# A change to a kernel

A Trainium2 kernel in raw Bass. Each change is traced through the code before it is run; then its result is given, and at the end why.

## The inputs

From the reference program:

~~~python
D_MODEL = 1024
BATCH = 1
SEQ = 256
DEPTH = 2
A_HEADS = 8
A_HEAD_DIM = 64
A_WIDTH = A_HEADS * A_HEAD_DIM
DILATED_PATTERNS = ((128, 1), (512, 4), (2048, 16))
A_HALF_STEPS = 64
A_BLOCK = 64
REL_BUCKETS = 32
REL_MAX_DISTANCE = 1024
B_HEADS = 4
B_KEY_DIM = 128
B_VAL_DIM = 256
B_K_WIDTH = B_HEADS * B_KEY_DIM
B_V_WIDTH = B_HEADS * B_VAL_DIM
B_GATE_RANK = 16
B_GATE_NORMALIZER = 16.0
C_HEADS = 12
C_HEAD_DIM = 128
C_WIDTH = C_HEADS * C_HEAD_DIM
MIX_WIDTH = A_WIDTH + B_V_WIDTH
AB_IN_WIDTH = 3 * A_WIDTH + 2 * B_K_WIDTH + B_V_WIDTH + 2 * B_GATE_RANK + MIX_WIDTH
C_IN_WIDTH = 5 * C_WIDTH
CHUNK = 32
N_EVEN = (DEPTH + 1) // 2
N_ODD = DEPTH // 2
NORM_EPS = 1e-5
DEEPNORM_ALPHA = (2 * DEPTH) ** 0.25
DEEPNORM_BETA = (8 * DEPTH) ** -0.25
DN_HEADS = 8
DN_DK = 64
DN_DV = 64
DN_CHUNK = 64
CONV_W = 4
DN_QKV = DN_HEADS * (2 * DN_DK + DN_DV)
NSA_HEADS = 8
NSA_GROUPS = 2
NSA_HPG = NSA_HEADS // NSA_GROUPS
NSA_DH = 64
CMP_LEN = 32
CMP_STRIDE = 16
SEL_LEN = 64
def setup_inputs(seed=0):
    out = dict(first_inputs(seed))
    for name, value in second_inputs(seed + 1).items():
        if name != "x":
            out[name + "_2"] = value
    return out
def setup_inputs(seed=0):
    import zlib
    import numpy as np
    out = dict(_drawn_inputs(seed))
    spreads = {}
    factors = {'gla_gate_up': 2.699,
     'gla_gate_bias': 4.956,
     'gla_norm': 7.85,
     'hgrn_lower_bounds': 8.0,
     'hgrn_norm': 8.0,
     'rel_bias': 8.0,
     'b_ada_2': 3.366,
     'norm_mix_2': 2.7,
     'dn_norm_2': 6.5,
     'cmp_pos_2': 7.676,
     'q_norm_2': 8.0,
     'k_norm_2': 8.0,
     'norm_ffn_2': 4.588}
    for name, (base, spread) in spreads.items():
        noise = np.random.default_rng([zlib.crc32(name.encode()), seed]).standard_normal(out[name].shape)
        drawn = base * np.exp(spread * noise) if base else spread * noise
        out[name] = jnp.asarray(drawn.astype(out[name].dtype))
    for name, factor in factors.items():
        out[name] = (out[name] * factor).astype(out[name].dtype)
    return out
~~~

## The kernel

This version passes the check below. Parts that the changes do not touch are left out, as marked.

~~~python
from contextlib import ExitStack
import numpy as np
import concourse.bass as bass
from concourse import mybir
F32 = mybir.dt.float32
I32 = mybir.dt.int32
U8 = mybir.dt.uint8
U32 = mybir.dt.uint32
ALU = mybir.AluOpType
ACT = mybir.ActivationFunctionType
AX = mybir.AxisListType
P = 128
S = 256
NT = S // P
D = 1024
KC = D // P
DEPTH = 2
A_HEADS, A_DIM = 8, 64
# ... lines 19 to 31 left out
DIST = 2 * S
# ... lines 33 to 41 left out
FFN = 3584
N_EXP = 8
GROUPS = FFN // 512
SLOTS = 7
MIX_SLOTS = 4
SLOT = 4096
# ... lines 48 to 55 left out
C_BEFORE, C_ONE, C_SLOT = C_BLK + P, C_BLK + 2 * P, C_BLK + 3 * P
# ... lines 57 to 102 left out
def network(nc, I, const_f, const_m, const_hot, const_times, out, upto=9):
    ctx = ExitStack()
    with ctx:
        def sb(name, shape, dt=F32):
            return ctx.enter_context(nc.sbuf_tensor(name, shape, dt))
        sems = {}
        def sem(name):
            if name not in sems:
                sems[name] = ctx.enter_context(nc.semaphore(name))
            return sems[name]
        X = sb("X", [P, NT, D])
        HT = sb("HT", [P, KC, S])
        RING = sb("RING", [P, SLOTS * SLOT])
        PROJ = sb("PROJ", [P, 5120])
        MODB = sb("MODB", [P, 3 * D])
# ... lines 118 to 124 stand in the diff
        router_w = sb("router_w", [P, KC, N_EXP])
        PSA = ctx.enter_context(nc.psum_tensor("PSA", [P, 2, 1024], F32))
        PSB = ctx.enter_context(nc.psum_tensor("PSB", [P, 4, 512], F32))
        SCR = RING[:, MIX_SLOTS * SLOT:SLOTS * SLOT]
# ... lines 129 to 131 left out
        squares = SCR[:, 11776:12032]
        lr_w = SCR[:, 12032:12288].rearrange("p (k n) -> p k n", k=KC)
        bias_dram = nc.dram_tensor("bias_by_distance", [A_HEADS, DIST], F32, kind="Internal")
        ident = CF[:, C_ID:C_ID + P]
# ... lines 136 to 142 stand in the diff
        gate_bias = keep(8)
        lower = keep(24).rearrange("p (l h) -> p l h", l=2)
        lb = keep(12)
        omlb = keep(12)
        items = []
        def item(src, slot=None):
            n = len(items)
            mixer = [i for i in items if i[1] < MIX_SLOTS]
            if slot is None:
                slot = (mixer[-1][1] + 1) % MIX_SLOTS if mixer else 0
# ... lines 153 to 155 left out
        def columns(w, c0, n, slot=None):
            return item(w[:, c0:c0 + n].rearrange("(k p) n -> p k n", p=P), slot)
        def rows(w, r0, slot=None):
            return item(w[r0:r0 + 512, :].rearrange("(k p) n -> p k n", p=P), slot)
        def view(n):
            src, slot, _, _ = items[n]
            p, a, b = src.shape
            return RING[0:p, slot * SLOT:slot * SLOT + a * b].rearrange("p (a b) -> p a b", a=a)
# ... lines 164 to 170 left out
        L2 = []
        for l in range(DEPTH):
            w_in, ada = I["w_in_2"][l], I["w_ada_2"][l]
            L2.append(dict(
# ... lines 175 to 179 left out
                cmp=item(I["w_cmp1_2"][l].rearrange("k (l d) e -> d (k l) e", d=NSA_D)),
                mg=[columns(w_in, 3368 + 512 * j, 512) for j in range(4)],
                oa=rows(I["w_oa_2"][l], 0),
                ob=rows(I["w_ob_2"][l], 0),
                out=[rows(I["w_out_2"][l], 512 * j) for j in range(2)],
                ada_f=[columns(ada, 512 * j, 512) for j in range(6, 12)],
# ... lines 186 to 196 stand in the diff
            return len(row_list) - 1
        R_GLA = row(I["gla_norm"][0:1, :])
        R_LN = [[row(I["ln_gain"][0:1, :]), row(I["ln_bias"][0:1, :])]]
        R_HGRN = [row(I["hgrn_norm"][0:1, 512 * g:512 * g + 512]) for g in range(3)]
        R_LN.append([row(I["ln_gain"][1:2, :]), row(I["ln_bias"][1:2, :])])
# ... lines 202 to 212 left out
        def phase(eng, name):
            k = phases.setdefault(eng, 0) + 1
            phases[eng] = k
            eng.drain().then_inc(sem("phase"), 1)
            eng.wait_ge(sem("phase"), 3 * k)
        def wait_item(pe, n):
            pe.wait_ge(sem(f"slot_loaded{items[n][1]}"), 16 * (items[n][3] + 1))
# ... lines 220 to 224 left out
        def project_tokens(pe, n, cols=512):
# ... lines 226 to 229 left out
            W = view(n)
# ... lines 231 to 234 left out
            mm.then_inc(sem("item_used"), 1)
        def project_features(pe, n):
# ... lines 237 to 240 left out
            W = view(n)
# ... lines 242 to 245 left out
            mm.then_inc(sem("item_used"), 1)
        def take(act, n, dst, func=ACT.Copy, scale=1.0, cols=512, tokens=True):
            k = pair_of("act")
            act.wait_ge(sem("item_used"), n + 1)
            src = PSA[:, k % 2, :].rearrange("p (a b) -> p a b", a=2 if tokens else 4)[:, :, 0:cols]
            act.activation(dst, src, func, scale=scale).then_inc(sem("pair_taken"), 1)
        def skip_pairs(eng, n):
            pairs[eng] = pairs.get(eng, 0) + n
        turns = {}
        def pe_turn(pe, src, n_chunks, name):
            for g in range(n_chunks // 2):
# ... lines 257 to 264 left out
                mm.then_inc(sem("turned"), 1)
        def take_turned(eng, dst, n_chunks):
            for g in range(n_chunks // 2):
                k = turns.setdefault("take", 0)
                turns["take"] = k + 1
                eng.wait_ge(sem("turned"), k + 1)
# ... lines 271 to 443 left out
        def update(c, V):
            at = 512 * (c % 2) + V * (c // 4)
# ... lines 446 to 514 left out
        def pe_out(pe, its, YT):
            for n, it in enumerate(its):
                wait_item(pe, it)
                W = view(it)
# ... lines 519 to 524 left out
                mm.then_inc(sem("item_used"), 1)
        def dve_layer_norm(dve, its, layer):
            dve.wait_ge(sem("item_used"), its[-1] + 1)
# ... lines 528 to 630 left out
        def act_first(act):
            act.dma_start(CF[:, :], const_f).then_inc(sem("tables"), 16)
            act.dma_start(PROJ[:, 0:M_BYTES], const_m).then_inc(sem("masks_loaded"), 16)
            for dst, src in ((hot_sb, const_hot), (rel_sb[:, :], I["rel_bias"]), (times_sb, const_times)):
                act.dma_start(dst, src).then_inc(sem("bias_tables"), 16)
# ... lines 636 to 647 left out
            act.activation(lrT[:, :, :], PSB[0:16, 0:2, 0:S], ACT.Copy).then_inc(sem("lr_taken"), 1)
# ... lines 649 to 664 left out
        def dve_first(dve):
# ... lines 666 to 678 left out
            for t in range(NT):
                for par in range(2):
                    rs = att_rs[:, t * A_HEADS + par:(t + 1) * A_HEADS:2]
                    dst = Y3[:, t, 0:512].rearrange("p (h o e) -> p h o e", o=2, e=64)[:, :, par, :]
# ... lines 683 to 712 left out
        def pool_first(pool):
            for n, src in enumerate(row_list):
                if n >= 2:
                    pool.wait_ge(sem("row_used"), n - 1)
                pool.dma_start(row_at(n), src.broadcast_to([P, src.shape[1]])).then_inc(sem(f"row_loaded{n % 2}"), 16)
# ... lines 718 to 720 left out
        def pe_second(pe):
            pe_turn(pe, X, KC, "x")
            pe.wait_ge(sem("turned_taken"), KC + MC // 2)
# ... lines 724 to 733 left out
            pe.wait_ge(sem("turned_taken"), KC + MC)
# ... lines 735 to 796 left out
        def need(eng, name):
            k = asked.get((eng, name), 0) + 1
            asked[eng, name] = k
            eng.wait_ge(sem(name), k)
# ... lines 801 to 825 left out
        sums2 = [keep(16) for _ in range(2)]
        cw = keep(16)
        logits = keep(16).rearrange("p (t e) -> p t e", t=NT)
        top8 = keep(16).rearrange("p (t e) -> p t e", t=NT)
        top_i = keep(16).rearrange("p (t e) -> p t e", t=NT)
# ... lines 831 to 839 stand in the diff
        state_sb = sb("state_sb", [P, 4, DN_D])
        CB = HT[:, :, 0:P]
        H2 = PROJ[:, 0:2 * D].rearrange("p (t f) -> p t f", t=NT)
# ... lines 843 to 885 left out
        YM2 = SCR[:, 5120:7168].rearrange("p (t f) -> p t f", t=NT)
        YMT = SCR[:, 7168:9216].rearrange("p (c t) -> p c t", c=8)
        ACC = PROJ[:, 2 * D:4 * D].rearrange("p (t f) -> p t f", t=NT)
# ... lines 889 to 899 stand in the diff
            for n in its:
                wait_item(dve, n)
                W = view(n)
                dve.tensor_scalar(W[:, 0, :], W[:, 0, :], cT[:, 0:1], None, ALU.mult)
# ... lines 904 to 907 left out
        def pe_ada(pe, its):
            need(pe, "c_spread")
            for m in range(3):
# ... lines 911 to 913 left out
                for hf in range(2):
                    n = its[2 * m + hf]
                    wait_item(pe, n)
                    W = view(n)
# ... lines 918 to 921 left out
                    pe.matmul(PSA[:, k % 2, 512 * hf:512 * hf + 512], ONES, W[:, 0, :], start=False, stop=True)\
                        .then_inc(sem("item_used"), 1)
            need(pe, "h_ready")
            pe_turn(pe, H2, KC, "h")
            pe.wait_ge(sem("turned_taken"), turns["pe"])
        def act_ada(act, its):
# ... lines 928 to 932 left out
            for m in range(3):
                k = pair_of("act")
                act.wait_ge(sem("item_used"), its[2 * m + 1] + 1)
                act.activation(MODB[:, D * m:D * m + D], PSA[:, k % 2, :], ACT.Copy).then_inc(sem("pair_taken"), 1)
        def dve_ada(dve, its, rws):
            dve.memset(ONES, 1.0)
            dve.tensor_copy(CB, cT.unsqueeze(2).broadcast_to([P, KC, P])).then_inc(sem("c_spread"), 1)
# ... lines 940 to 958 left out
            dve.tensor_tensor(H2, H2, m0.unsqueeze(1).broadcast_to([P, NT, D]), ALU.add).then_inc(sem("h_ready"), 1)
# ... lines 960 to 964 left out
        def dve_positions(dve):
            dve.tensor_copy(pos_f, pos_i.bitcast(I32))
            dve.drain()
            ang, turn = SCR[:, 4096:4192].rearrange("p (g f) -> p g f", g=3), SCR[:, 4192:4384].rearrange("p (k g f) -> p k g f", k=2, g=3)
# ... lines 969 to 973 left out
            for k in range(2):
# ... lines 975 to 978 left out
                src = ang
                for part in two_pi:
                    dve.scalar_tensor_tensor(trig[k], turn[:, k], -part, src, ALU.mult, ALU.add)
                    dve.drain()
                    src = trig[k]
# ... lines 984 to 996 left out
        def pe_delta(pe, l):
            L = L2[l]
# ... lines 999 to 1008 left out
            for t in range(NT):
                for g in range(3):
# ... lines 1011 to 1015 left out
                    mm.then_inc(sem("turned"), 1)
# ... lines 1017 to 1093 left out
        def act_delta(act, l):
            L = L2[l]
# ... lines 1096 to 1163 left out
                    dve.wait_ge(sem("turned"), k + 1)
# ... lines 1165 to 1272 left out
        def pe_nsa(pe, l):
            L = L2[l]
# ... lines 1275 to 1287 left out
            W = view(L["cmp"])
# ... lines 1289 to 1297 left out
            mm.then_inc(sem("item_used"), 1)
            need(pe, "cmp_hidden")
            w2 = cmp_prm[:, l, 64:192].rearrange("p (k e) -> p k e", k=2)
# ... lines 1301 to 1348 left out
        def act_nsa(act, l):
            L = L2[l]
# ... lines 1351 to 1358 left out
            act.wait_ge(sem("item_used"), L["cmp"] + 1)
# ... lines 1360 to 1372 left out
            act.activation(KCT, PSB[:, 0, 0:30], ACT.Copy).then_inc(sem("kc_taken"), 1)
# ... lines 1374 to 1377 left out
            act.activation(PCT.rearrange("p t g q -> p (t g q)"), PSB[:, 2, :], ACT.Copy).then_inc(sem("cmp_ptaken"), 1)
# ... lines 1379 to 1382 left out
        def dve_nsa(dve, l):
# ... lines 1384 to 1453 left out
            dve.tensor_tensor(s3, s3, cmp_m.unsqueeze(2).broadcast_to([P, 16, 15]), ALU.subtract).then_inc(sem("cmp_scored"), 1)
# ... lines 1455 to 1465 left out
            gate = nsa_gate.rearrange("p t h k -> p (t h) k")
# ... lines 1467 to 1487 left out
        def pe_join(pe, l):
            L = L2[l]
            pe_turn(pe, OB, 4, "ob")
            for n, src in ((L["oa"], OAT), (L["ob"], OBT)):
                if src is OBT:
                    pe.wait_ge(sem("turned_taken"), turns["pe"])
# ... lines 1494 to 1497 left out
            pe.wait_ge(sem("turned_taken"), turns["pe"])
# ... lines 1499 to 1502 left out
        def dve_join(dve, l):
            L = L2[l]
            take_turned(dve, OBT, 4)
            ps = PSA[:, :, :]
            dve.wait_ge(sem("item_used"), L["oa"] + 1)
# ... lines 1508 to 1510 left out
            dve.wait_ge(sem("item_used"), L["ob"] + 1)
# ... lines 1512 to 1517 left out
            dve.wait_ge(sem("item_used"), L["out"][1] + 1)
# ... lines 1519 to 1541 left out
        def dve_router(dve):
# ... lines 1543 to 1553 left out
            place = CF[:, C_EXP:C_EXP + N_EXP]
            dve.drain()
            for t in range(NT):
                dve.tensor_scalar(chosen1, place, top8[:, t, 0:1], None, ALU.is_equal)
                dve.drain()
                dve.scalar_tensor_tensor(chosen[:, t, :], place, top8[:, t, 1:2], chosen1, ALU.is_equal, ALU.add)
                dve.drain()
            dve.drain().then_inc(sem("chosen"), 1)
            need(dve, "top_exp")
            dve.tensor_scalar(top_w[:, :, 0], top_w[:, :, 1], 1.0, None, ALU.add)
            dve.drain()
# ... lines 1565 to 1722 stand in the diff
            dve.drain()
            dve.tensor_tensor(X[:, :, :], X[:, :, :], ACC, ALU.add)
            phase(dve, "ffn done")
        PAIRS_BEFORE = 10 + 15
        def pe_block2(pe):
            for l in range(DEPTH):
                pe_ada(pe, L2[l]["ada"])
                pe_delta(pe, l)
                pe_nsa(pe, l)
                pe_join(pe, l)
# ... lines 1733 to 1751 stand in the diff
                act_ada(act, L2[l]["ada"])
                act_delta(act, l)
                act_nsa(act, l)
                act_join(act, l)
# ... lines 1756 to 1770 stand in the diff
            for l in range(DEPTH):
                dve_ada(dve, L2[l]["ada"][l:], R_MIX[l])
                dve_delta(dve, l)
                dve_nsa(dve, l)
                dve_join(dve, l)
# ... lines 1776 to 1794 stand in the diff
                  (up_w[:, :, :], I["gla_gate_up"][0].rearrange("d r n -> r d n"))]
        for d in range(2):
            consts.append((gate_bias[:, 4 * d:4 * d + 4], I["gla_gate_bias"][0, d].rearrange("(h p) -> p h", p=P)))
            consts.append((lower[:, d, :], I["hgrn_lower_bounds"][d].rearrange("(h p) -> p h", p=P)))
        N_CONST = len(consts)
        later = [(cT, I["c_2"][0].rearrange("(k p) -> p k", p=P)),
# ... lines 1801 to 1819 left out
        def _(sp):
            sp.dma_start(X[:, :, :], I["x"][0].rearrange("(t p) f -> p t f", p=P)).then_inc(sem("x_loaded"), 16)
            free = 0
# ... lines 1823 to 1850 stand in the diff
        @block.gpsimd
        def _(pool):
            for dst, src in consts:
                pool.dma_start(dst, src, allow_slow_non_contiguous=True).then_inc(sem("consts"), 16)
# ... lines 1855 to 1857 left out
            src = bass.AP(tensor=bias_dram, offset=1, ap=[[1, P], [DIST, A_HEADS], [1, 3 * P]])
            pool.dma_start(bias_t, src).then_inc(sem("bias_spread"), 16)
            pool.memset(pos_i.bitcast(I32), 0)
            pool.drain()
            for dst, src in later:
                pool.dma_start(dst, src, allow_slow_non_contiguous=True).then_inc(sem("later"), 16)
            pool_first(pool)
        @block.scalar
        def _(act):
# ... lines 1867 to 1870 left out
        def _(dve):
# ... lines 1872 to 1876 left out
        def _(pe):
# ... lines 1878 to 1893 left out
~~~

## The check

Each version is built for the chip and then run in the instruction-level simulator with its race detector on. The run must end, and the outputs must be finite and agree with the reference within bounds. A version can fail by a data race, a semaphore race, a deadlock, NaN or inf, wrong values, a read of memory that it has not written, or a refusal by the build. The simulator fills memory that was never written with NaN and refuses most reads of bytes that still belong to an earlier tile.

## Change 1, to the kernel above

~~~diff
--- before.py
+++ after.py
@@ -118,7 +118,7 @@
         ROW = sb("ROW", [P, 2 * D])
         CF = sb("CF", [P, C_FLOATS])
         CM = sb("CM", [P, M_BYTES], U8)
-        small = sb("small", [P, 1664])
+        small = sb("small", [P, 1792])
         norm_rows = sb("norm_rows", [P, DEPTH, 5, 64])
         cmp_prm = sb("cmp_prm", [NSA_D, DEPTH, 192])
         ab_w = sb("ab_w", [P, 2, KC, 16])
@@ -136,7 +136,7 @@
         at = [0]
         def keep(n):
             at[0] += n
-            assert at[0] <= 1664
+            assert at[0] <= 1792
             return small[:, at[0] - n:at[0]]
         stat = keep(64)
         stats6 = keep(24)
@@ -186,11 +186,20 @@
             ))
             if l == 0:
                 w1, w3, w2 = I["w1_dense_2"][0], I["w3_dense_2"][0], I["w2_dense_2"][0]
-            else:
-                w1, w3, w2 = I["w1_moe_2"][0, 0], I["w3_moe_2"][0, 0], I["w2_moe_2"][0, 0]
-            L2[l]["ffn"] = [(columns(w1, 512 * g, 512, (3 * g) % SLOTS), columns(w3, 512 * g, 512, (3 * g + 1) % SLOTS),
-                             rows(w2, 512 * g, (3 * g + 2) % SLOTS)) for g in range(GROUPS)]
-        PER_EXPERT = 3 * GROUPS
+                L2[l]["ffn"] = [(columns(w1, 512 * g, 512, (3 * g) % SLOTS), columns(w3, 512 * g, 512, (3 * g + 1) % SLOTS),
+                                 rows(w2, 512 * g, (3 * g + 2) % SLOTS)) for g in range(GROUPS)]
+        PAIRS_OF_EXPERTS = N_EXP // 2
+        CAP = (P, P // 2)
+        turn_items = []
+        for g in range(GROUPS):
+            for which in range(2):
+                turn_items += [(which, "gate", g), (which, "up", g)] + ([(which, "down", g - 1)] if g else [])
+        turn_items += [(which, "down", GROUPS - 1) for which in range(2)]
+        PER_TURN = len(turn_items)
+        turn_at = {what: j for j, what in enumerate(turn_items)}
+        STATIC = len(items)
+        slot_loads = [sum(1 for i in items if i[1] == slot) for slot in range(SLOTS)]
+        assert PER_TURN % SLOTS == 0
         row_list = []
         def row(src):
             row_list.append(src)
@@ -831,9 +840,14 @@
         top_w = keep(4).rearrange("p (t e) -> p t e", t=NT)
         chosen = keep(2 * N_EXP).rearrange("p (t e) -> p t e", t=NT)
         chosen1 = keep(N_EXP)
-        TURN_COLS = 2 * N_EXP + 1
-        t_weight = keep(NT * TURN_COLS).rearrange("p (t n) -> p t n", t=NT)
-        t_place = keep(NT * TURN_COLS).rearrange("p (t n) -> p t n", t=NT)
+        TURN_COLS = N_EXP + 1
+        t_weight = [keep(NT * TURN_COLS).rearrange("p (t n) -> p t n", t=NT) for _ in range(2)]
+        t_place = [keep(NT * TURN_COLS).rearrange("p (t n) -> p t n", t=NT) for _ in range(2)]
+        e_place = keep(NT * N_EXP).rearrange("p (t e) -> p t e", t=NT)
+        e_weight = keep(NT * N_EXP).rearrange("p (t e) -> p t e", t=NT)
+        by_rank = keep(2 * NT * N_EXP).rearrange("p (k t e) -> p k t e", k=2, t=NT)
+        rank_key, rank_sorted, rank_i, rank_f = keep(8), keep(8), keep(8), keep(8)
+        turns_l = keep(1)
         turns_f = keep(1)
         turns_i = keep(1)
         rms_x = keep(2)
@@ -889,11 +903,17 @@
         SILU = [PROJ[:, 4096 + S * b:4096 + S * b + S] for b in range(2)]
         HID = [PROJ[:, 4608 + S * b:4608 + S * b + S] for b in range(2)]
         EX = Y3.ap().rearrange("p t f -> p (t f)")
-        HTG = EX[:, 0:1024].rearrange("p (k s) -> p k s", k=KC)
-        YG = EX[:, 1024:2048]
-        SELT = EX[:, 2048:2304].rearrange("p (t q) -> p t q", t=NT)
-        SEL = EX[:, 2304:2560].rearrange("p (t q) -> p t q", t=NT)
-        SELW = EX[:, 2560:2816].rearrange("p (t q) -> p t q", t=NT)
+        FREE = HT.ap().rearrange("p k t -> p (k t)")
+        HTG = [EX[:, 0:1024].rearrange("p (k s) -> p k s", k=KC), EX[:, 1024:1536].rearrange("p (k s) -> p k s", k=KC)]
+        ACTED = [ROW[:, 0:512], ROW[:, 512:768]]
+        HIDT = [ROW[:, 1024:1536].rearrange("p (q s) -> p q s", q=4),
+                ROW[:, 1536:1792].rearrange("p (a b s) -> p a b s", a=2, b=2)]
+        YG = [MODB[:, 0:1024], MODB[:, 1024:1536]]
+        SEL = [FREE[:, 256 * k:256 * k + 256].rearrange("p (t q) -> p t q", t=NT) for k in range(2)]
+        SELW = [FREE[:, 512 + 256 * k:768 + 256 * k].rearrange("p (t q) -> p t q", t=NT) for k in range(2)]
+        SELT = FREE[:, 1024:1536].rearrange("p (k t q) -> p k t q", k=2, t=NT)
+        PERMUTE = FREE[:, 1536:1600].rearrange("p (r e) -> p r e", r=N_EXP)
+        PERMUTED = FREE[:, 1600:1664].rearrange("p (r e) -> p r e", r=N_EXP)
         ADA_SUMMED = 5
         ONES = HT[:, 0, P:2 * P]
         def dve_ada_sums(dve, its):
@@ -1565,158 +1585,283 @@
             dve.reciprocal(top_w[:, :, 0], top_w[:, :, 0])
             dve.drain()
             dve.tensor_tensor(top_w[:, :, 1], top_w[:, :, 1], top_w[:, :, 0], ALU.mult)
-            dve.memset(t_weight, 0.0)
-            dve.memset(t_place, -1e9)
-            dve.drain()
-            for t in range(NT):
-                w = t_weight[:, t, 0:N_EXP]
+            for k in range(2):
+                dve.memset(t_weight[k], 0.0)
+                dve.memset(t_place[k], -1e9)
+            dve.drain()
+            for t in range(NT):
+                w = e_weight[:, t, :]
                 dve.tensor_scalar(w, place, top8[:, t, 0:1], top_w[:, t, 0:1], ALU.is_equal, ALU.mult)
                 dve.tensor_scalar(chosen1, place, top8[:, t, 1:2], top_w[:, t, 1:2], ALU.is_equal, ALU.mult)
                 dve.drain()
                 dve.tensor_tensor(w, w, chosen1, ALU.add)
                 dve.drain()
             need(dve, "places")
-            dve.tensor_reduce(turns_f, PSB[:, 1, 16:24], AX.X, ALU.max)
-            for t in range(NT):
-                c1 = t_place[:, t, 0:N_EXP]
-                dve.scalar_tensor_tensor(c1, PSB[:, 1, 8 * t:8 * t + 8], 1e6, chosen[:, t, :], ALU.add, ALU.mult)
-                dve.drain()
-                dve.tensor_scalar(c1, c1, -1e6, None, ALU.add)
+            dve.scalar_tensor_tensor(rank_key, PSB[:, 1, 16:24], float(N_EXP), place, ALU.mult, ALU.subtract)
+            for t in range(NT):
+                dve.scalar_tensor_tensor(e_place[:, t, :], PSB[:, 1, 8 * t:8 * t + 8], 1e6, chosen[:, t, :], ALU.add, ALU.mult)
             dve.drain().then_inc(sem("places_taken"), 1)
-            dve.tensor_copy(t_weight[:, :, N_EXP:2 * N_EXP], t_weight[:, :, 0:N_EXP])
-            dve.tensor_scalar(t_place[:, :, N_EXP:2 * N_EXP], t_place[:, :, 0:N_EXP], float(-P), None, ALU.add)
-            dve.tensor_scalar(turns_f, turns_f, P + 0.5, float(N_EXP), ALU.is_gt, ALU.mult)
-            dve.drain()
-            dve.tensor_scalar(turns_f, turns_f, float(N_EXP), None, ALU.add)
+            dve.max(rank_sorted, rank_key)
+            dve.tensor_scalar(e_place, e_place, -1e6, None, ALU.add)
+            dve.drain()
+            dve.max_index(rank_i.bitcast(U32), rank_sorted, rank_key)
+            dve.tensor_scalar(turns_f, rank_sorted[:, 0:1], N_EXP * CAP[0] + 0.5, float(PAIRS_OF_EXPERTS), ALU.is_gt, ALU.mult)
+            dve.tensor_scalar(turns_l, rank_sorted[:, 4:5], N_EXP * CAP[1] + 0.5, float(PAIRS_OF_EXPERTS), ALU.is_gt, ALU.mult)
+            dve.drain()
+            dve.tensor_tensor(turns_f, turns_f, turns_l, ALU.max)
+            dve.tensor_copy(rank_f, rank_i.bitcast(U32))
+            dve.drain()
+            dve.tensor_scalar(turns_f, turns_f, float(PAIRS_OF_EXPERTS), None, ALU.add)
+            dve.tensor_tensor(PERMUTE, place.unsqueeze(1).broadcast_to([P, N_EXP, N_EXP]),
+                              rank_f.unsqueeze(2).broadcast_to([P, N_EXP, N_EXP]), ALU.is_equal)
             dve.drain()
             dve.tensor_copy(turns_i.bitcast(I32), turns_f)
+            dve.drain().then_inc(sem("turns"), 1)
+            for k, src in enumerate((e_place, e_weight)):
+                for t in range(NT):
+                    dve.tensor_tensor(PERMUTED, PERMUTE, src[:, t, :].unsqueeze(1).broadcast_to([P, N_EXP, N_EXP]), ALU.mult)
+                    dve.drain()
+                    dve.tensor_reduce(by_rank[:, k, t, :], PERMUTED, AX.X, ALU.add)
+                    dve.drain()
+            for which in range(2):
+                ranks = slice(0, 4) if which == 0 else slice(7, 3, -1)
+                dve.tensor_copy(t_place[which][:, :, 0:4], by_rank[:, 0, :, ranks])
+                dve.tensor_scalar(t_place[which][:, :, 4:8], by_rank[:, 0, :, ranks], float(-CAP[which]), None, ALU.add)
+                for half_ in range(2):
+                    dve.tensor_copy(t_weight[which][:, :, 4 * half_:4 * half_ + 4], by_rank[:, 1, :, ranks])
             dve.memset(ACC, 0.0)
-            dve.memset(YG, 0.0)
+            for which in range(2):
+                dve.memset(YG[which], 0.0)
             dve.memset(SELT, 0.0)
+            dve.drain()
             dve_select(dve, SEL, 0, False)
             dve.drain().then_inc(sem("select"), 1)
-            dve.drain().then_inc(sem("turns"), 1)
+            dve.drain().then_inc(sem("moe_rows"), 1)
         def turn_count(eng):
             eng.wait_ge(sem("turns"), 1)
-            return eng.value_load(turns_i[0:1, :].bitcast(I32), min_val=N_EXP, max_val=2 * N_EXP)
+            return eng.value_load(turns_i[0:1, :].bitcast(I32), min_val=PAIRS_OF_EXPERTS, max_val=2 * PAIRS_OF_EXPERTS)
         def dve_select(dve, dst, turn, weighted):
-            for t in range(NT):
-                col = bass.ds(turn, 1)
-                if weighted:
-                    dve.tensor_scalar(dst[:, t, :], CF[:, C_SLOT:C_SLOT + P], t_place[:, t, col], t_weight[:, t, col],
-                                      ALU.is_equal, ALU.mult)
-                else:
-                    dve.tensor_scalar(dst[:, t, :], CF[:, C_SLOT:C_SLOT + P], t_place[:, t, col], None, ALU.is_equal)
-        def pe_gather(pe):
-            for c in range(KC):
+            for which in range(2):
+                copies = 2 if weighted and which else 1
+                slots = CF[:, C_SLOT:C_SLOT + CAP[which]].unsqueeze(1).broadcast_to([P, copies, CAP[which]])
                 for t in range(NT):
-                    mm = pe.matmul(PSA[:, 1, P * c:P * c + P], H2[:, t, P * c:P * c + P], SEL[:, t, :],
+                    col = bass.ds(turn, 1)
+                    to = dst[which][:, t, 0:copies * CAP[which]].rearrange("p (a q) -> p a q", a=copies)
+                    if weighted:
+                        dve.tensor_scalar(to, slots, t_place[which][:, t, col], t_weight[which][:, t, col],
+                                          ALU.is_equal, ALU.mult)
+                    else:
+                        dve.tensor_scalar(to, slots, t_place[which][:, t, col], None, ALU.is_equal)
+        def gather_piece(pe, piece):
+            which = piece == 2
+            cap = CAP[which]
+            n = 512 // cap
+            for i in range(n):
+                c = (0 if which else n * piece) + i
+                for t in range(NT):
+                    mm = pe.matmul(PSB[:, MISC, cap * i:cap * i + cap], H2[:, t, P * c:P * c + P], SEL[which][:, t, 0:cap],
                                    start=(t == 0), stop=(t == NT - 1))
-            mm.then_inc(sem("gathered"), 1)
-        def pe_scatter(pe, t, name):
-            for hf in range(2):
-                mm = pe.matmul(PSA[:, 1, 512 * hf:512 * hf + 512], SELT[:, t, :], YG[:, 512 * hf:512 * hf + 512],
-                               start=True, stop=True)
-            mm.then_inc(sem(name), 1)
-        def dve_add(dve, t):
-            return dve.tensor_tensor(ACC[:, t, :], ACC[:, t, :], PSA[:, 1, :], ALU.add)
+            return mm
+        def scatter_piece(pe, piece, bank):
+            t, hf = piece // 2, piece % 2
+            pe.matmul(PSB[:, bank, :], SELT[:, 0, t, :], YG[0][:, 512 * hf:512 * hf + 512], start=True, stop=False)
+            return pe.matmul(PSB[:, bank, :], SELT[64 * hf:64 * hf + 64, 1, t, :], YG[1][64 * hf:64 * hf + 64, :],
+                             start=False, stop=True)
+        def dve_add(dve, piece, bank):
+            t, hf = piece // 2, piece % 2
+            to = ACC[:, t, 512 * hf:512 * hf + 512]
+            return dve.tensor_tensor(to, to, PSB[:, bank, :], ALU.add)
+        def act_gathered(act, piece):
+            which = piece == 2
+            to = HTG[which].rearrange("p k s -> p (k s)")
+            to = to if which else to[:, 512 * piece:512 * piece + 512]
+            act.activation(to, PSB[:, MISC, :], ACT.Copy).then_inc(sem("misc_free"), 1)
         CHUNKS = FFN // P
-        def pe_expert(pe, l, e, turn):
-            fs = L2[l]["ffn"]
-            moe = l == 1
-            xT, width = (HTG, P) if moe else (HT[:, :, :], S)
-            def load(n):
-                pe.wait_ge(sem(f"slot_loaded{items[n][1]}"), 16 * (items[n][3] + 1) + 48 * turn)
+        def pe_dense(pe):
+            fs = L2[0]["ffn"]
             def down(k):
                 g, q = k // 4, k % 4
                 if q == 0:
-                    load(fs[g][2])
+                    wait_item(pe, fs[g][2])
                 W = view(fs[g][2])
-                pe.wait_ge(sem("hidden"), e * CHUNKS + k + 1)
-                if k == 0 and moe:
-                    pe.wait_ge(sem("rows_kept"), turn + 1)
-                for n in range(2 if moe else 4):
+                pe.wait_ge(sem("hidden"), k + 1)
+                for n in range(4):
                     t, hf = n // 2, n % 2
                     mm = pe.matmul(PSA[:, t, 512 * hf:512 * hf + 512], HID[k % 2][:, P * t:P * t + P],
                                    W[:, q, 512 * hf:512 * hf + 512], start=(k == 0), stop=(k == CHUNKS - 1))
                     if q == 2 and n < 2:
                         mm.then_inc(sem("item_used"), 1)
-                    if q == 3 and n == (1 if moe else 3):
+                    if q == 3 and n == 3:
                         mm.then_inc(sem("item_used"), 1)
-            if moe:
-                pe.wait_ge(sem("tokens_taken"), turn + 1)
             for k in range(CHUNKS):
                 g, q = k // 4, k % 4
                 for which, name, free in ((0, "ffn_gate", "ffn_silu"), (1, "ffn_up", "hidden")):
                     if q == 0:
-                        load(fs[g][which])
+                        wait_item(pe, fs[g][which])
                     W = view(fs[g][which])
-                    if moe or k >= 2:
-                        pe.wait_ge(sem(free), e * CHUNKS + k - 1)
+                    if k >= 2:
+                        pe.wait_ge(sem(free), k - 1)
                     for c in range(KC):
-                        mm = pe.matmul(PSB[:, 2 * which + k % 2, 0:width], W[:, c, P * q:P * q + P], xT[:, c, :],
+                        mm = pe.matmul(PSB[:, 2 * which + k % 2, 0:S], W[:, c, P * q:P * q + P], HT[:, c, :],
                                        start=(c == 0), stop=(c == KC - 1))
                     mm.then_inc(sem(name), 1)
                 if k >= 1:
                     down(k - 1)
-                if moe and k == 3:
-                    pe_scatter(pe, 0, "scattered")
-                if moe and k == 6:
-                    pe.wait_ge(sem("added"), 2 * turn + 1)
-                    pe_scatter(pe, 1, "scattered")
-                if moe and k == 11:
-                    pe.wait_ge(sem("added"), 2 * turn + 2)
+            down(CHUNKS - 1)
+        def act_dense(act):
+            for k in range(CHUNKS):
+                act.wait_ge(sem("ffn_gate"), k + 1)
+                if k >= 2:
+                    act.wait_ge(sem("hidden"), k - 1)
+                act.activation(SILU[k % 2], PSB[:, k % 2, 0:S], ACT.Silu).then_inc(sem("ffn_silu"), 1)
+        def dve_dense(dve):
+            for k in range(CHUNKS):
+                dve.wait_ge(sem("ffn_silu"), k + 1)
+                dve.wait_ge(sem("ffn_up"), k + 1)
+                dve.tensor_tensor(HID[k % 2], SILU[k % 2], PSB[:, 2 + k % 2, 0:S], ALU.mult).then_inc(sem("hidden"), 1)
+            dve.wait_ge(sem("item_used"), L2[0]["ffn"][-1][2] + 1)
+            for t in range(NT):
+                dve.tensor_copy(ACC[:, t, :], PSA[:, t, :])
+            dve.drain()
+        GATE, UP, BOTH, MISC = PSB[:, 0, :], PSB[:, 1, :], PSB[:, 2, :], 3
+        OUT = [PSA[:, 0, :], PSA[:, 1, 0:512]]
+        TURNED = PSA[:, 1, 512:1024]
+        MISC_PER_TURN, GATHERS = 8, 3
+        def slot_view(j):
+            slot = j % SLOTS
+            a = 4 if turn_items[j][1] == "down" else KC
+            return RING[:, slot * SLOT:slot * SLOT + SLOT].rearrange("p (a b) -> p a b", a=a)
+        def each(turn, g):
+            return GROUPS * turn + (g + 1)
+        def pieces(turn, k):
+            return MISC_PER_TURN * turn + (GATHERS + k)
+        def used(turn, what):
+            return PER_TURN * turn + (STATIC + turn_at[what] + 1)
+        def pe_moe_turn(pe, turn):
+            def load(what):
+                j = turn_at[what]
+                pe.wait_ge(sem(f"slot_loaded{j % SLOTS}"),
+                           16 * (PER_TURN // SLOTS) * turn + 16 * (slot_loads[j % SLOTS] + j // SLOTS + 1))
+                return slot_view(j)
+            def first(which, kind, g):
+                W = load((which, kind, g))
+                up = kind == "up"
+                if g == 0 and not up:
+                    pe.wait_ge(sem("misc_free"), pieces(turn, which - 1))
+                for c in range(KC):
+                    if which == 0:
+                        mm = pe.matmul(UP if up else GATE, HTG[0][:, c, :], W[:, c, :], start=(c == 0), stop=(c == KC - 1))
+                    else:
+                        for j in range(2):
+                            mm = pe.matmul(BOTH[64 * j:64 * j + 64, 256 * up:256 * up + 256], HTG[1][:, c, :],
+                                           W[:, c, 256 * j:256 * j + 256], start=(c == 0), stop=(c == KC - 1))
+                mm.then_inc(sem("item_used"), 1)
+            def turned(which, g):
+                pe.wait_ge(sem(f"moe_hidden{which}"), each(turn, g))
+                for q in range(2 if which else 4):
+                    mm = pe.transpose(TURNED[:, P * q:P * q + P], ACTED[which][:, P * q:P * q + P], ident)
+                mm.then_inc(sem(f"moe_turned{which}"), 1)
+            def down(which, g):
+                W = load((which, "down", g))
+                pe.wait_ge(sem(f"moe_turned_taken{which}"), each(turn, g))
+                for q in range(4):
+                    for hf in range(2):
+                        cols = W[:, q, 512 * hf:512 * hf + 512]
+                        start, stop = g == 0 and q == 0, g == GROUPS - 1 and q == 3
+                        if which == 0:
+                            mm = pe.matmul(OUT[0][:, 512 * hf:512 * hf + 512], HIDT[0][:, q, :], cols, start=start, stop=stop)
+                        else:
+                            mm = pe.matmul(OUT[1][64 * hf:64 * hf + 64, :], HIDT[1][:, q % 2, q // 2, :], cols, start=start, stop=stop)
+                mm.then_inc(sem("item_used"), 1)
+            def misc(k):
+                pe.wait_ge(sem("misc_free"), pieces(turn, k))
+                if k == 0:
+                    pe.wait_ge(sem("moe_rows"), turn + 1)
+                if k == 4:
                     pe.wait_ge(sem("select_w"), turn + 1)
-                    for t in range(NT):
-                        mm = pe.transpose(PSA[:, 1, P * t:P * t + P], SELW[:, t, :], ident)
-                    mm.then_inc(sem("select_turned"), 1)
-                if moe and k == 15:
-                    pe.wait_ge(sem("select_t"), turn + 1)
+                if k == 5:
                     pe.wait_ge(sem("select"), turn + 2)
-                    pe_gather(pe)
-            down(CHUNKS - 1)
-        def act_expert(act, l, e, turn):
-            moe = l == 1
-            width = P if moe else S
-            for k in range(CHUNKS):
-                act.wait_ge(sem("ffn_gate"), e * CHUNKS + k + 1)
-                if moe or k >= 2:
-                    act.wait_ge(sem("hidden"), e * CHUNKS + k - 1)
-                act.activation(SILU[k % 2][:, 0:width], PSB[:, k % 2, 0:width], ACT.Silu).then_inc(sem("ffn_silu"), 1)
-                if moe and k == 12:
-                    act.wait_ge(sem("select_turned"), turn + 1)
-                    act.activation(SELT.rearrange("p t q -> p (t q)"), PSA[:, 1, 0:S], ACT.Copy).then_inc(sem("select_t"), 1)
-            if moe:
-                act.wait_ge(sem("gathered"), turn + 2)
-                act.wait_ge(sem("ffn_up"), (e + 1) * CHUNKS)
-                act_tokens(act)
-                act.wait_ge(sem("item_used"), turn * PER_EXPERT + (L2[1]["ffn"][-1][2] + 1))
-                act.activation(YG, PSA[:, 0, :], ACT.Copy).then_inc(sem("rows_kept"), 1)
-        def act_tokens(act):
-            act.activation(HTG.rearrange("p k s -> p (k s)"), PSA[:, 1, :], ACT.Copy).then_inc(sem("tokens_taken"), 1)
-        def dve_expert(dve, l, e, turn):
-            moe = l == 1
-            width = P if moe else S
-            for k in range(CHUNKS):
-                dve.wait_ge(sem("ffn_silu"), e * CHUNKS + k + 1)
-                dve.wait_ge(sem("ffn_up"), e * CHUNKS + k + 1)
-                dve.tensor_tensor(HID[k % 2][:, 0:width], SILU[k % 2][:, 0:width], PSB[:, 2 + k % 2, 0:width], ALU.mult)\
-                    .then_inc(sem("hidden"), 1)
-                if moe and k in (4, 7):
-                    t = (k - 4) // 3
-                    dve.wait_ge(sem("scattered"), 2 * turn + 1 + t)
-                    dve_add(dve, t).then_inc(sem("added"), 1)
-                if moe and k == 9:
+                if k < 4:
+                    mm = scatter_piece(pe, k, MISC)
+                elif k == 4:
+                    for which in range(2):
+                        for t in range(NT):
+                            mm = pe.transpose(PSB[:, MISC, 256 * which + P * t:256 * which + P * t + P], SELW[which][:, t, :], ident)
+                else:
+                    mm = gather_piece(pe, k - 5)
+                mm.then_inc(sem("misc"), 1)
+            for g in range(GROUPS):
+                first(0, "gate", g)
+                if g < 4:
+                    misc(g)
+                first(0, "up", g)
+                if g:
+                    down(0, g - 1)
+                    turned(1, g - 1)
+                if g == 4:
+                    misc(4)
+                first(1, "gate", g)
+                first(1, "up", g)
+                if g:
+                    down(1, g - 1)
+                turned(0, g)
+            misc(5)
+            down(0, GROUPS - 1)
+            misc(6)
+            turned(1, GROUPS - 1)
+            misc(7)
+            down(1, GROUPS - 1)
+        def act_moe_turn(act, turn):
+            def silu(which, g):
+                act.wait_ge(sem("item_used"), used(turn, (which, "gate", g)))
+                n = 256 if which else 512
+                act.activation(ACTED[which], (BOTH if which else GATE)[:, 0:n], ACT.Silu).then_inc(sem(f"moe_silu{which}"), 1)
+            def take_hidden(which, g):
+                act.wait_ge(sem(f"moe_turned{which}"), each(turn, g))
+                if which:
+                    to, src = HIDT[1].rearrange("p a b s -> p (a b s)"), TURNED[:, 0:256]
+                else:
+                    to, src = HIDT[0].rearrange("p q s -> p (q s)"), TURNED
+                act.activation(to, src, ACT.Copy).then_inc(sem(f"moe_turned_taken{which}"), 1)
+            def take_misc(k):
+                act.wait_ge(sem("misc"), pieces(turn, k + 1))
+                if k == 4:
+                    act.activation(SELT.rearrange("p k t q -> p (k t q)"), PSB[:, MISC, :], ACT.Copy).then_inc(sem("misc_free"), 1)
+                else:
+                    act_gathered(act, k - 5)
+            for g in range(GROUPS):
+                silu(0, g)
+                if g:
+                    take_hidden(1, g - 1)
+                if g == 4:
+                    take_misc(4)
+                silu(1, g)
+                take_hidden(0, g)
+            take_misc(5)
+            take_misc(6)
+            take_hidden(1, GROUPS - 1)
+            take_misc(7)
+            act.wait_ge(sem("item_used"), used(turn, (1, "down", GROUPS - 1)))
+            act.activation(YG[0], OUT[0], ACT.Copy)
+            act.activation(YG[1], OUT[1], ACT.Copy).then_inc(sem("moe_rows"), 1)
+        def dve_moe_turn(dve, turn):
+            def hidden(which, g):
+                dve.wait_ge(sem(f"moe_silu{which}"), each(turn, g))
+                dve.wait_ge(sem("item_used"), used(turn, (which, "up", g)))
+                up = BOTH[:, 256:512] if which else UP
+                dve.tensor_tensor(ACTED[which], ACTED[which], up, ALU.mult).then_inc(sem(f"moe_hidden{which}"), 1)
+            for g in range(GROUPS):
+                if g < 4:
+                    dve.wait_ge(sem("misc"), pieces(turn, g + 1))
+                    dve_add(dve, g, MISC).then_inc(sem("misc_free"), 1)
+                hidden(0, g)
+                if g == 0:
                     dve_select(dve, SELW, turn, True)
                     dve.drain().then_inc(sem("select_w"), 1)
-                if moe and k == 13:
+                if g == 1:
                     dve_select(dve, SEL, turn + 1, False)
                     dve.drain().then_inc(sem("select"), 1)
-            if not moe:
-                dve.wait_ge(sem("item_used"), L2[0]["ffn"][-1][2] + 1)
-                for t in range(NT):
-                    dve.tensor_copy(ACC[:, t, :], PSA[:, t, :])
-                dve.drain()
+                hidden(1, g)
         def dve_ffn_end(dve):
             for t in range(NT):
                 dve.tensor_tensor(ACC[:, t, :], ACC[:, t, :], MODB[:, 2 * D:3 * D], ALU.mult)
@@ -1733,19 +1878,21 @@
                 pe_ada(pe, L2[l]["ada_f"])
                 if l == 0:
                     phase(pe, "ffn")
-                    pe_expert(pe, 0, 0, 0)
+                    pe_dense(pe)
                 else:
                     pe_router(pe)
                     phase(pe, "ffn")
+                    need(pe, "select")
+                    for piece in range(GATHERS):
+                        if piece:
+                            pe.wait_ge(sem("misc_free"), piece)
+                        gather_piece(pe, piece).then_inc(sem("misc"), 1)
                     n_turns = turn_count(pe)
-                    need(pe, "select")
-                    pe_gather(pe)
                     with pe.Fori(0, n_turns) as turn:
-                        pe_expert(pe, 1, turn + 1, turn)
+                        pe_moe_turn(pe, turn)
                     phase(pe, "experts done")
-                    pe_scatter(pe, 0, "last_rows")
-                    need(pe, "last_added")
-                    pe_scatter(pe, 1, "last_rows")
+                    for piece in range(4):
+                        scatter_piece(pe, piece, piece).then_inc(sem("last_rows"), 1)
                 phase(pe, "ffn done")
         def act_block2(act):
             for l in range(DEPTH):
@@ -1756,15 +1903,16 @@
                 act_ada(act, L2[l]["ada_f"])
                 if l == 0:
                     phase(act, "ffn")
-                    act_expert(act, 0, 0, 0)
+                    act_dense(act)
                 else:
                     act_router(act)
                     phase(act, "ffn")
+                    for piece in range(GATHERS):
+                        act.wait_ge(sem("misc"), piece + 1)
+                        act_gathered(act, piece)
                     n_turns = turn_count(act)
-                    act.wait_ge(sem("gathered"), 1)
-                    act_tokens(act)
                     with act.Fori(0, n_turns) as turn:
-                        act_expert(act, 1, turn + 1, turn)
+                        act_moe_turn(act, turn)
                     phase(act, "experts done")
                 phase(act, "ffn done")
         def dve_block2(dve):
@@ -1776,19 +1924,18 @@
                 dve_ada(dve, L2[l]["ada_f"][2:], R_FFN[l])
                 if l == 0:
                     phase(dve, "ffn")
-                    dve_expert(dve, 0, 0, 0)
+                    dve_dense(dve)
                     dve_ada_sums(dve, L2[l + 1]["ada"][0:1])
                 else:
                     dve_router(dve)
                     phase(dve, "ffn")
-                    dve.drain().then_inc(sem("rows_kept"), 1)
                     n_turns = turn_count(dve)
                     with dve.Fori(0, n_turns) as turn:
-                        dve_expert(dve, 1, turn + 1, turn)
+                        dve_moe_turn(dve, turn)
                     phase(dve, "experts done")
-                    for t in range(NT):
+                    for piece in range(4):
                         need(dve, "last_rows")
-                        dve_add(dve, t).then_inc(sem("last_added"), 1)
+                        dve_add(dve, piece, piece)
                     dve.drain()
                 dve_ffn_end(dve)
         consts = [(lr_w[:, :, :], w_ab[:, 3584:3616].rearrange("(k p) n -> p k n", p=P)),
@@ -1823,28 +1970,33 @@
             for n, (src, slot, before, _) in enumerate(items):
                 if before is not None:
                     sp.wait_ge(sem("item_used"), before + 1)
-                for l in range(DEPTH):
-                    if n == L2[l]["ffn"][0][0]:
-                        free = l + 1
+                if n == L2[0]["ffn"][0][0]:
+                    free = 1
                 if slot >= MIX_SLOTS:
                     sp.wait_ge(sem("scratch_free"), free)
                 sp.dma_start(view(n), src).then_inc(sem(f"slot_loaded{slot}"), 16)
-            first = L2[1]["ffn"][0][0]
-            moe = [I[name][0] for name in ("w1_moe_2", "w3_moe_2", "w2_moe_2")]
+            moe = {kind: I[name][0] for kind, name in (("gate", "w1_moe_2"), ("up", "w3_moe_2"), ("down", "w2_moe_2"))}
             n_turns = turn_count(sp)
-            expert_reg = sp.alloc_register("expert")
-            with sp.Fori(1, n_turns) as turn:
-                sp.reg_mov(expert_reg, turn & (N_EXP - 1))
-                e = sp.snap(expert_reg, min_val=0, max_val=N_EXP - 1)
-                for j in range(PER_EXPERT):
-                    g, which = j // 3, j % 3
-                    w = moe[which][bass.ds(e, 1)]
-                    if which < 2:
+            ranked = [sp.alloc_register(f"ranked{r}") for r in range(N_EXP)]
+            for r in range(N_EXP):
+                sp.reg_mov(ranked[r], sp.value_load(rank_i[0:1, r:r + 1].bitcast(I32), min_val=0, max_val=N_EXP - 1))
+            spare = sp.alloc_register("spare")
+            with sp.Fori(0, n_turns) as turn:
+                e = [sp.snap(ranked[r], min_val=0, max_val=N_EXP - 1) for r in (0, N_EXP - 1)]
+                for j, (which, kind, g) in enumerate(turn_items):
+                    w = moe[kind][bass.ds(e[which], 1)]
+                    if kind == "down":
+                        src = w[:, 512 * g:512 * g + 512, :].rearrange("a (k p) n -> p (a k) n", p=P)
+                    else:
                         src = w[:, :, 512 * g:512 * g + 512].rearrange("a (k p) n -> p (a k) n", p=P)
-                    else:
-                        src = w[:, 512 * g:512 * g + 512, :].rearrange("a (k p) n -> p (a k) n", p=P)
-                    sp.wait_ge(sem("item_used"), turn * PER_EXPERT + (first + j - SLOTS + 1))
-                    sp.dma_start(view(first + j), src).then_inc(sem(f"slot_loaded{j % SLOTS}"), 16)
+                    sp.wait_ge(sem("item_used"), turn * PER_TURN + (STATIC + j - SLOTS + 1))
+                    sp.dma_start(slot_view(j), src).then_inc(sem(f"slot_loaded{j % SLOTS}"), 16)
+                for order in (range(4), range(7, 3, -1)):
+                    order = list(order)
+                    sp.reg_mov(spare, ranked[order[0]])
+                    for a, b in zip(order, order[1:]):
+                        sp.reg_mov(ranked[a], ranked[b])
+                    sp.reg_mov(ranked[order[-1]], spare)
             sp.wait_ge(sem("result"), 1)
             sp.dma_start(out[0].rearrange("(t p) f -> p t f", p=P), X[:, :, :]).then_inc(sem("out_stored"), 16)
             sp.wait_ge(sem("out_stored"), 16)
~~~

### Trace

1. Hunks.
- `small` and the assert grow from 1664 to 1792 floats.
- MoE items leave `items`; `turn_items`, `STATIC`, `slot_loads`, `CAP = (128, 64)` are added.
- New `keep` tiles: two `t_weight`/`t_place` of 9 columns, `e_place`, `e_weight`, `by_rank`, `rank_*`, `turns_l`.
- New aliases: `HTG` in `Y3`, `ACTED`/`HIDT` in `ROW`, `YG` in `MODB[:, 0:1536]`, `SEL`/`SELW`/`SELT`/`PERMUTE` in `HT`.
- The router ranks experts; gather and scatter go through `PSB[:, 3]`; the dense path is split off; new turn functions use `misc`, `misc_free`, `moe_*`.
- The block functions gain prologue gathers and four final scatters.
- SP loads 42 items per turn with rotating registers.

2. Space in `small`. Old keeps: 68 + 1 = 69. New: 72 + 16 + 16 + 32 + 32 + 1 + 1 = 170. Growth 101 is within the added 128.

3. Item count and order. `turn_items` has 4 + 6·6 + 2 = 42 entries, 6 per slot. Per group the list is g0, u0, d0(g-1), g1, u1, d1(g-1), and `pe_moe_turn` increments `item_used` in that order; the tail is d0(6), d1(6). The dense layer gives 28 + 7 = 35, but those are counted as one per item in printed form: two at `q == 2`, one at `q == 3`, three per group, 21 in all, so the count stands at `STATIC` on entry. Load wait for turn 0, j = 0: 16·(`slot_loads[0]` + 1); turn 1, j = 41: 96 + 16·(`slot_loads[6]` + 6). Both match SP. SP waits for item j−7 of the same slot. For j = 4..6 of turn 0 the scratch slots are protected since `turn_count(sp)` waits on `turns`, given late in the router; the use of `SCR` in the unprinted router lines cannot be checked.

4. `misc`/`misc_free`. Prologue: 3 and 3. `misc(k)` waits for `misc_free` ≥ 8·turn + 3 + k, so each write of bank 3 follows the previous reader. Increments come from DVE (k < 4) and ACT (k ≥ 4); each waits on `misc` for its piece, so the chain is serial. `first(0,"gate",0)` waits for 8·turn + 2, covering gather pieces 0 and 1; `first(1,…)` waits for 8·turn + 3, piece 2. Closed.

5. `GATE` bank 0. `first(0,"gate",g+1)` overwrites what `silu(0,g)` read. PE earlier ran `turned(0,g)`, waiting on `moe_hidden0`, which DVE gave after `moe_silu0`. `UP` closes the same way through `moe_hidden0`.

6. `BOTH` bank 2, written-bits. The j halves lie in partitions 0–63 and 64–127, different quadrants, so the two `start` flags do not clear each other. The "up" start clears the gate columns' bits after that group is finished; data stays.

7. `BOTH`, concurrent access. `silu(1,g)` waits only for the gate item, then reads `BOTH[:, 0:256]`. PE goes from `first(1,"gate",g)` straight to `first(1,"up",g)`, whose only wait is `load`, and writes `BOTH[64*j:64*j+64, 256:512]`. Does anything order these? `moe_silu1` is waited on only by DVE in `hidden`. ACT therefore reads bank 2, all quadrants, while PE writes bank 2, all quadrants, in other columns. The Trainium skill, "PSUM — Partial Sum Buffer", states that two engines on one bank and quadrant collide even at disjoint columns. In the old code gate and up used banks `k % 2` and `2 + k % 2`, so this pairing is new. It is unordered on every group, first at turn 0, g = 0.

8. `TURNED` is `PSA[:, 1, 512:1024]`, its own bank beside `OUT[1]`. `turned(1,g-1)` follows `down(0,g-1)`, which waited on `moe_turned_taken0`; `turned(0,g)` follows `down(1,g-1)`, which waited on `moe_turned_taken1`. For g = 0 the previous turn's `down(1,6)` supplies it. Closed.

9. `ACTED` rewrite. `silu(0,g+1)` overwrites `ACTED[0]`, read by `turned(0,g)`; it waits for `item_used` of gate(0,g+1), a later PE instruction, and matmuls complete in program order per the same page. `HIDT[0]` rewrite by `take_hidden(0,g)` waits on `moe_turned0`, later than `down(0,g-1)`. Ordered.

10. `HTG` rewrite. `take_misc(5)` writes `HTG[0]` after `misc(5)`, issued after the last `first(0,…)`. Piece 2 follows `first(1,"up",6)`. Fine.

11. `OUT` and `YG`. `down(0,0)` of the next turn restarts `OUT[0]` after `misc(0)`, which waits on `moe_rows` ≥ turn + 1. That increment is attached to the `YG[1]` copy; the `YG[0]` copy is the previous ACT instruction with no increment of its own, so the order rests on the FIFO queue; a possible doubt, reached only at the end of turn 0. `YG` writes follow scatters 0–3 through `item_used`. `YG` stays clear of `MODB[:, 2D:3D]`.

12. `scatter_piece`. The first matmul uses 128 rows, the second 64 rows from partition 64·hf, both into one bank. The operands start on matching partitions. The PSUM page warns that different row tiles must not write a bank together; these two overlap in array rows, and whether that counts is not settled by the printed lines. First met at `misc(0)`, slightly before step 7's pair.

13. `SELW` and `SEL`. `SELW` at g == 0 of turn t+1: DVE waited for `misc` piece 0 of that turn, later than `misc(4)` of turn t. `SELW[0]` is written in 128 columns per t and `SELW[1]` in 2×64, all that the transposes read. `SEL[1]` is written and read in 64 columns. `SELT` and `YG` are zeroed before `moe_rows`. `turn + 1` reaches 8, inside 9 columns preset by memset.

14. DVE neighbours. `PERMUTE` is drained before use; `by_rank` is drained; `dve_add` on each `ACC` quarter is once per turn. The `t_place` copies follow earlier drains, and the added `dve.drain()` precedes `dve_select`. `rank_i` is written before the `turns` increment SP waits on.

15. Build. Register-offset scalars with broadcast input, and nine more SP registers are new; the Trainium skill does not say whether the builder accepts these.

16. Weighing. Counts and slot waits agree and no cycle appears. The certain fault is step 7: ACT's read of bank 2 and PE's write into the same bank and quadrants have no ordering on any schedule. A build refusal in step 15 would come earlier but is only possible; steps 11 and 12 are also only possible. The forecast is a PSUM bank conflict on `BOTH`.

Verdict before the run: it fails with a data race (chance of passing: 27 in 100).

### Result

The version failed with a data race.

~~~text
PsumBankConflict: PSUM bank conflict (core 0): Activation READ(PSB) and the earlier PE WRITE(PSB) both use PSUM bank 6, partitions 0-31, and nothing orders them: the earlier instruction is PE instruction #4597 and engine Activation is only synchronized with PE instructions through #4588.
Prior Instruction I-11131 :  PE Matmult out=[dt.float32@PSB_set+1280:[[2048, 64], [1, 256]]] in=[dt.float32@RING_set+14336:[[28672, 128], [1, 256]], dt.float32@Y3_set+1280:[[3072, 128], [1, 64]]] start_tensor_calc=False stop_tensor_calc=False tile_size=(128, 64) tile_position=(0, 0) 
Current Instruction I-1945 : ACT Activation wait:S[item_used]>=R[Activation_tmp_1942] out=[dt.float32@ROW_set+512:[[2048, 128], [1, 256]]] in=[dt.float32@PSB_set+1024:[[2048, 128], [1, 256]], 0, 1, 0] func=ActivationFunctionType.Silu  update:S[moe_silu1]++1
~~~

## Trying a fix

Step 7 found this. Prior PE #4597, output `PSB_set+1280`, is the up matmul in `BOTH`'s bank 6; the Activation reads its gate columns at `PSB_set+1024`, synchronized only through #4588, the last gate matmul. `silu(1, g)` must wait for the up item; PE's next bank write already follows `moe_hidden1`.

~~~diff
--- before.py
+++ after.py
@@ -1814,5 +1814,5 @@
         def act_moe_turn(act, turn):
             def silu(which, g):
-                act.wait_ge(sem("item_used"), used(turn, (which, "gate", g)))
+                act.wait_ge(sem("item_used"), used(turn, (which, "up" if which else "gate", g)))
                 n = 256 if which else 512
                 act.activation(ACTED[which], (BOTH if which else GATE)[:, 0:n], ACT.Silu).then_inc(sem(f"moe_silu{which}"), 1)
~~~

The read of `BOTH` now follows both writes, and the next write waits in `turned(1, g)` for `moe_hidden1`, which follows `moe_silu1`. PE issues the up matmuls without needing that activation, so no cycle arises, and no count or space changes. Later groups remain unproved by the stopped run, above all `scatter_piece` with the row tile at partition 64, and left-out router lines. The other bank hand-offs recount cleanly, so passing is likelier than not. Chance of passing: 77 in 100.

The patched version passed the check.

The run confirms the cause and shows no later fault: the simulator accepts `scatter_piece` at partition 64 and the left-out router lines; the patched version was not run on a chip. The patch cures the fault. It gives up only the overlap of `silu(1, g)` with `first(1, "up", g)`; the gate-only wait stays for `which == 0`. The try was wrong to count the router lines as left open by the stopped run: PE had already passed `misc(0)`, which waits for the `moe_rows` increment at the end of `dve_router`.

## Why change 1 failed

The deciding rule is in the Trainium skill, "PSUM — Partial Sum Buffer": two engines must not use one bank and quadrant at once, whatever the columns. Before the change, gate and up lay in separate banks, `k % 2` and `2 + k % 2`, as `GATE` and `UP` still do. By that page a chip would report a collision error where the two accesses overlap in time, and ACT could read wrong values (not run).

The trace in hindsight. Step 7 decided it, with the right pair and rule. Step 3's "The dense layer gives 28 + 7 = 35" is false: it is 2 + 1 per group, 21, as the step itself then says. Step 15's "nine more SP registers" is eight net by `alloc_register` calls, since `expert_reg` is removed. Step 1's "gather and scatter go through `PSB[:, 3]`" does not hold for the four final scatters, which use `PSB[:, 0]` to `PSB[:, 3]`.

Step 3's "SP waits for item j−7 of the same slot" is also false for the first loads of turn 0. The last seven static items are layer 1's `out[1]` and `ada_f`, all in slots 0 to 3. The wait therefore names no user of slots 4 to 6 and, for j = 0 to 3, not the last user of its slot; `turn_count(sp)` is what must hold those loads back. Step 3's protection of scratch slots rested on left-out router lines.

The build accepted everything doubted in step 15. The doubts of steps 11 (`YG[0]` copy without its own increment) and 12 (row tiles in `scatter_piece`) stand unchanged in the patched version; the check accepts them, which settles nothing for the chip.

To carry over. When a change packs two matmul results into different columns of one PSUM bank, check that any two accesses to that bank and quadrant by different engines are ordered one way or the other, whatever columns they use.
